# A change to a kernel

A Trainium2 kernel in Tile. Each change is traced through the code before it is run; then its result is given, and at the end why.

## The inputs

From the reference program:

~~~python
D_MODEL = 1024
BATCH = 1
SEQ = 256
DEPTH = 2
N_HEADS = 16
HEAD_DIM = D_MODEL // N_HEADS
CONV_WIDTH = 31
D_FF = ((8 * D_MODEL // 3) + 127) // 128 * 128
N_EXPERTS = 8
TOP_K = 2
Q_BLOCK = 128
EPS = 1e-6
N_A_LAYERS = (DEPTH + 1) // 2
N_B_LAYERS = DEPTH - N_A_LAYERS
N_DENSE = (DEPTH + 1) // 2
N_MOE = DEPTH // 2
FORGET_BIAS_MEAN = 2.0
N_MIXERS = 2
N_POOL_LAYERS = (DEPTH + 1) // 2
N_ATTN_LAYERS = DEPTH // 2
POOL_WINDOWS = (2, 4, 8, 16)
N_POOL_GROUPS = len(POOL_WINDOWS)
POOL_GC = D_MODEL // N_POOL_GROUPS
HEAD_DIM_2 = 64
N_HEADS_2 = D_MODEL // HEAD_DIM_2
N_KV_HEADS = 4
N_GROUPS = N_HEADS_2 // N_KV_HEADS
WINDOW = 128
BLOCK = 128
QKV_DIM = (N_HEADS_2 + 2 * N_KV_HEADS) * HEAD_DIM_2
D_FF_2 = 2816
CONV_W = 3
RMS_EPS = 1e-6
_drawn_inputs = setup_inputs
def setup_inputs(seed=0):
    out = dict(first_inputs(seed))
    for name, value in second_inputs(seed + 1).items():
        if name != "x":
            out[name + "_2"] = value
    return out
def setup_inputs(seed=0):
    import zlib
    import numpy as np
    out = dict(_drawn_inputs(seed))
    spreads = {}
    factors = {'pool_b_2': 2.817, 'attn_b_qkv_2': 4.136, 'ffn_conv_b_2': 3.291}
    for name, (base, spread) in spreads.items():
        noise = np.random.default_rng([zlib.crc32(name.encode()), seed]).standard_normal(out[name].shape)
        drawn = base * np.exp(spread * noise) if base else spread * noise
        out[name] = jnp.asarray(drawn.astype(out[name].dtype))
    for name, factor in factors.items():
        out[name] = (out[name] * factor).astype(out[name].dtype)
    return out
~~~

## The kernel

This version passes the check below. Parts that the changes do not touch are left out, as marked.

~~~python
import numpy as np
import concourse.bass as bass
import concourse.tile as tile
from concourse import mybir
F32 = mybir.dt.float32
F32R = mybir.dt.float32r
I32 = mybir.dt.int32
AF = mybir.ActivationFunctionType
ALU = mybir.AluOpType
AX = mybir.AxisListType
PSUM = bass.MemoryType.PSUM
P = 128
S = 256
D = 1024
NT = D // P
FF = 2816
NP_FF = FF // 256
EPS = 1e-6
NEG = -1.0e30
NE = 8
EXP_UNITS = 33
TAPS = 31
HEAD_SCALE = 0.125
PE_TAPS = (8, 8, 8, 14)
RAW_BUFS = 5
HL_BUFS = 3
VECS = ["gm0", "gf0", "gkv", "gm1", "gf1", "gfin", "hm0", "hf0", "hm1", "hf1", "hfin"]
CONST_A = [(n, 8) for n in VECS] + [
    ("cbin", 16), ("cwdw", 8 * TAPS), ("cbdw", 8), ("lng", 8), ("lnb", 8), ("cbo", 8),
    ("ident", 128), ("one", 128)]
# ... lines 31 to 37 stand in the diff
        off[name] = (n, w)
        n += w
    return off, n
OFF_A, NA = offsets(CONST_A)
OFF_B, NB = offsets(CONST_B)
QPERM = [h for i in range(4) for h in (i, 4 + i)] + [h for i in range(4) for h in (8 + i, 12 + i)]
ATT1 = "q0 q1 s0 v00 v01 t0 s1 p0 q2 v10 t1 s2 p1 v11 q3 o0 t2 s3 p2 o1 o2:0123 t3 o2:45+ p3 o2:67+ o3".split()
ATT2 = "q0 q1 s0 v q2 t0 s1 p0 q3 t1 s2 p1 o0 t2 s3 p2 o1 o2:0123 t3 o2:45+ p3 o2:67+ o3".split()
def unit_plan():
    u = []
    for p in range(4):
        u.append(("conv", "col", "conv_w_in", 1024 + 256 * p))
        u.append(("conv", "col", "conv_w_in", 256 * p))
    for p in range(4):
        u.append(("conv", "row", "conv_w_out", 256 * p))
    def ffn(ph, gate, up, g0, u0, down):
        for p in range(NP_FF):
            u.append((ph, "col", gate, g0 + 256 * p))
            u.append((ph, "col", up, u0 + 256 * p))
            if p > 1:
                u.append((ph, "row", down, 256 * (p - 2)))
        for p in (NP_FF - 2, NP_FF - 1):
            u.append((ph, "row", down, 256 * p))
    ffn("ffn", "gate", "up", 0, 0, "down")
    for p in range(4):
        u.append(("att", "col", "w_kvf", 256 * p))
    for what in ATT1:
        if what[0] == "q":
            u.append(("att", "col", "w_q", 256 * int(what[1])))
        elif what[0] == "v":
            u.append(("att", "half", "w_kvf", (4 * int(what[2]), 1024 + 512 * int(what[1]))))
        elif what[0] == "o" and what[-1] != "+":
            u.append(("att", "row", "w_o", 256 * int(what[1])))
    for e in range(NE):
        for c in range(5):
            for w in ("mgate", "mup"):
                for k0 in (0, 4):
                    u.append(("moe", "half", (w, e), (k0, 512 * c)))
            for r in range(2):
                u.append(("moe", "row", ("mdown", e), 512 * c + 256 * r))
        u.append(("moe", "col", ("mgate", e), 2560))
        u.append(("moe", "col", ("mup", e), 2560))
        u.append(("moe", "row", ("mdown", e), 2560))
    u.append(("pool", "pool", "pool", 0))
    ffn("ffa", "in0", "in0", FF, 0, "out0")
    u.append(("at2", "col", "qkv", 1024))
    for what in ATT2:
        if what[0] == "q":
            u.append(("at2", "colq", "qkv", int(what[1])))
        elif what[0] == "v":
            u.append(("at2", "col", "qkv", 1280))
        elif what[0] == "o" and what[-1] != "+":
            u.append(("at2", "rowq", "o2", int(what[1])))
    ffn("ffb", "in1", "in1", FF, 0, "out1")
    return u
PLAN = unit_plan()
# ... lines 94 to 107 left out
def consumption(phases):
    order = []
    base = {}
    for i, (ph, *_r) in enumerate(PLAN):
        base.setdefault(ph, i)
    for ph in ("conv", "ffn", "att", "moe", "pool", "ffa", "at2", "ffb"):
        if ph not in phases:
            continue
        idx = [i for i, r in enumerate(PLAN) if r[0] == ph]
        if ph == "moe":
            order += [base["moe"] + k for k in moe_order()]
        elif ph == "pool":
# ... lines 120 to 123 left out
def pack_weights(I):
    src = {
        "conv_w_in": I["conv_w_in"][0], "conv_w_out": I["conv_w_out"][0],
        "gate": I["ffn_w_gate"][0], "up": I["ffn_w_up"][0], "down": I["ffn_w_down"][0],
        "w_kvf": I["w_kvf"], "w_q": I["w_q"][0], "w_o": I["w_o"][0],
        "in0": I["ffn_w_in_2"][0], "out0": I["ffn_w_out_2"][0],
        "in1": I["ffn_w_in_2"][1], "out1": I["ffn_w_out_2"][1],
        "qkv": I["attn_w_qkv_2"][0], "o2": I["attn_w_o_2"][0],
    }
    for e in range(NE):
        src["mgate", e] = I["moe_w_gate"][0, e]
        src["mup", e] = I["moe_w_up"][0, e]
        src["mdown", e] = I["moe_w_down"][0, e]
    ws = np.empty((len(PLAN), P, 2048), np.float32)
    cols = np.concatenate([np.arange(64 * h, 64 * h + 64) for h in QPERM])
    for i, (_ph, kind, name, a) in enumerate(PLAN):
        dst = ws[i]
        if kind == "pool":
            w = I["pool_w_2"][0]
            dst.reshape(P, 4, 2, 256)[...] = w.reshape(4, 2, P, 256).transpose(2, 0, 1, 3)
            continue
        w = src[name]
        if kind == "col":
            dst.reshape(P, 8, 256)[...] = w[:, a:a + 256].reshape(8, P, 256).transpose(1, 0, 2)
        elif kind == "colq":
            n = 256 * a
            dst.reshape(P, 8, 256)[...] = w[:, cols[n:n + 256]].reshape(8, P, 256).transpose(1, 0, 2)
        elif kind == "half":
            k0, n0 = a
            dst.reshape(P, 4, 512)[...] = \
                w[k0 * P:(k0 + 4) * P, n0:n0 + 512].reshape(4, P, 512).transpose(1, 0, 2)
        elif kind == "row":
            dst.reshape(P, 2, 1024)[...] = w[a:a + 256].reshape(2, P, 1024).transpose(1, 0, 2)
        elif kind == "rowq":
# ... lines 158 to 172 stand in the diff
           "triu": (r[:, None] <= r[None, :]), "strict": (r[:, None] < r[None, :]),
           "cmask": np.where(r[None, :] <= r[:, None], 0.0, NEG),
           "iota": np.broadcast_to(r[None, :], (P, P))}
    q = r[:, None]
    d0 = q - r[None, :]
    d1 = q + P - np.arange(2 * P)[None, :]
    d = np.concatenate([d0, d1], axis=1)
    out["dist"] = np.where((d >= 0) & (d < P), d, 1.0e32)
    e = np.arange(8)
    out["lt8"] = np.broadcast_to((e[None, :] < e[:, None]).reshape(1, 64), (P, 64))
    return {k: np.ascontiguousarray(v, dtype=np.float32) for k, v in out.items()}
def pack_consts(I):
    def vec(v):
        return np.asarray(v).reshape(-1, P).T
    def rep(v):
        v = np.asarray(v).reshape(1, -1)
        return np.broadcast_to(v, (P, v.shape[1]))
# ... lines 190 to 196 stand in the diff
        "hm0": vec(I["norm_mix_2"][0]), "hf0": vec(I["norm_ffn_2"][0]),
        "hm1": vec(I["norm_mix_2"][1]), "hf1": vec(I["norm_ffn_2"][1]), "hfin": vec(I["norm_f_2"]),
        "cbin": vec(I["conv_b_in"][0]),
        "cwdw": I["conv_w_dw"][0].reshape(TAPS, 8, P).transpose(2, 1, 0).reshape(P, 8 * TAPS),
        "cbdw": vec(I["conv_b_dw"][0]), "lng": vec(I["conv_ln_g"][0]), "lnb": vec(I["conv_ln_b"][0]),
        "cbo": vec(I["conv_b_out"][0]),
        "pb": vec(I["pool_b_2"][0]), "psc": vec(I["pool_scale_2"][0]),
        "bq": vec(bqkv[:1024][perm]), "bk": vec(bqkv[1024:1280]), "bv": rep(bqkv[1280:]),
        "sink": rep(I["attn_sinks_2"][0][QPERM]),
        "bf": np.concatenate([I["b_f"], np.zeros(P - 16, np.float32)])[:, None], "rb": rep(I["router_b"][0]),
        "wf": I["w_kvf"][:, 2048:].reshape(8, P, 16).transpose(1, 0, 2).reshape(P, 128),
        "rw": I["router_w"][0].reshape(8, P, 8).transpose(1, 0, 2).reshape(P, 64),
    })
    for i in range(2):
        c[f"fw{i}"] = I["ffn_conv_w_2"][i].reshape(3, 44, P).transpose(2, 1, 0).reshape(P, 132)
        c[f"fb{i}"] = vec(I["ffn_conv_b_2"][i])
    a = np.concatenate([c[n] for n, _ in CONST_A], axis=1)
    b = np.concatenate([c[n] for n, _ in CONST_B], axis=1)
    return np.ascontiguousarray(a), np.ascontiguousarray(b)
def pack(I):
# ... lines 217 to 225 stand in the diff
        self.rawp, self.hp, self.lp = pools
        self.raw, self.hi, self.lo = {}, {}, {}
        self.nload = self.nh = self.nl = self.pos = 0
    def load(self):
        i = self.nload
        if i >= len(self.order):
# ... lines 232 to 238 stand in the diff
        self.nload += 1
    def fill(self):
        while self.nload < len(self.order) and len(self.raw) < RAW_BUFS:
            self.load()
    def h(self):
        while self.nh < min(len(self.order), self.pos + HL_BUFS + 1):
            i = self.nh
            if i not in self.native:
                if i not in self.raw:
                    break
                self.hi[i] = self.hp.tile([P, 2048], F32R, name="wh")
                self.nc.scalar.activation(out=self.hi[i], in_=self.raw[i], func=AF.Copy)
            self.nh += 1
    def l(self, most=9):
        while most and self.nl < min(self.nh, self.pos + HL_BUFS):
            i = self.nl
            if i not in self.native:
                most -= 1
                t = self.lp.tile([P, 2048], F32R, name="wl")
                self.nc.vector.tensor_tensor(out=t, in0=self.raw.pop(i), in1=self.hi[i].bitcast(F32),
                                             op=ALU.subtract)
# ... lines 260 to 262 left out
    def cur(self, ahead=0):
        i = self.pos + ahead
        return (self.raw[i], None) if i in self.native else (self.hi[i], self.lo[i])
    def adv(self):
        i = self.pos
        if i in self.native:
            self.raw.pop(i)
        else:
            self.hi.pop(i)
            self.lo.pop(i)
# ... lines 273 to 283 left out
class Builder:
    def __init__(self, tc, A, phases, dump, ctx):
# ... lines 286 to 288 left out
        self.cp = ep(tc.tile_pool(name="consts", bufs=1))
        self.rawp = ep(tc.tile_pool(name="rawp", bufs=RAW_BUFS))
# ... lines 291 to 293 left out
        self.wk = ep(tc.tile_pool(name="wk", bufs=2))
        self.sm = ep(tc.tile_pool(name="sm", bufs=3))
        self.dram = ep(tc.tile_pool(name="dram", bufs=1, space=bass.MemoryType.DRAM))
        self.ps = ep(tc.tile_pool(name="ps", bufs=4, space=PSUM))
        ep(tc.manual_schedule())
        self.x = self.cp.tile([P, NT, S], F32, name="x")
        self.ca = self.cp.tile([P, NA], F32, name="ca")
        self.cb = self.cp.tile([P, NB], F32, name="cb")
# ... lines 302 to 306 left out
        self.st = Stream(nc, (self.rawp, self.hp, self.lp), A["ws"], A["band"], order, native)
        self.st.fill()
        nc.sync.dma_start(out=self.cb, in_=A["cb"])
        self.ident = self.c("ident")
        self.one = self.c("one")
# ... lines 312 to 317 left out
    def c(self, name, i=0, n=None):
        if name in OFF_A:
            t, (o, w) = self.ca, OFF_A[name]
        else:
            t, (o, w) = self.cb, OFF_B[name]
        if n is None:
            return t[:, o:o + w]
        return t[:, o + i:o + i + n]
    def big(self, dt, name):
        return self.b8.tile([P, 2048], dt, name=name, tag="b8")
    def bank(self, tag, dt=F32):
        return self.ps.tile([P, 512], dt, name="ps_" + tag, tag=tag)
    def mm(self, out, lhsT, rhs, start, stop):
        self.nc.tensor.matmul(out, lhsT, rhs, start=start, stop=stop, skip_group_check=True)
    def mm3(self, out, lh, ll, rh, rl, start, stop):
        self.mm(out, lh, rh, start, False)
        self.mm(out, lh, rl, False, False)
        self.mm(out, ll, rh, False, stop)
    def unit_B(self, tag, xs):
        H, L = self.st.cur()
        ps = self.bank(tag)
# ... lines 339 to 350 left out
    def unit_down(self, acc, acts, first, last, tiles=range(NT)):
        units = [self.st.cur(i) for i in range(len(acts))]
        for j in tiles:
            o = acc[j // 2][:, (j % 2) * S:(j % 2 + 1) * S]
            for i, (xh, xl) in enumerate(acts):
                H, L = units[i]
                for m in range(2):
                    w = slice(m * 1024 + j * P, m * 1024 + j * P + P)
                    a = slice(m * S, (m + 1) * S)
                    self.mm3(o, H[:, w], L[:, w], xh[:, a], xl[:, a],
                             first and i == 0 and m == 0 and j % 2 == 0, last and i == len(acts) - 1 and m == 1)
    def parts(self):
        t = self.wk.tile([P, 1024], F32R, name="parts", tag="y4", bufs=4)
        return t[:, 0:512], t[:, 512:1024]
    def split(self, src, h, l):
        self.nc.scalar.activation(out=h, in_=src, func=AF.Copy)
        self.nc.vector.tensor_tensor(out=l, in0=src, in1=h.bitcast(F32), op=ALU.subtract)
# ... lines 368 to 371 left out
    def sum_mm(self, ps, col, sq, b, first, last):
        for jj in range(2):
            for t in range(2):
                self.mm(ps[:, col + 2 * t:col + 2 * t + 2],
                        sq[:, jj * S + t * P:jj * S + t * P + P], self.one[:, 0:2],
                        first and b == 0 and jj == 0 and t == 0, last and b == 3 and jj == 1 and t == 1)
    def sums_pe(self, tiles):
        ps = self.bank("g")
# ... lines 380 to 382 left out
    def sums(self, total):
        ps = self.bank("g")
        for t in range(2):
            self.mm(ps[:, 2 * t:2 * t + 2], total[:, t * P:t * P + P], self.one[:, 0:2], True, True)
        return ps[:, 0:4:2]
    def plus(self, t, u):
        self.nc.vector.tensor_tensor(out=t, in0=t, in1=u, op=ALU.add)
# ... lines 390 to 396 left out
    def rstd(self, ss):
        v = self.sm.tile([P, 2], F32, name="v")
        self.nc.vector.tensor_scalar(v, ss, 1.0 / D, EPS, op0=ALU.mult, op1=ALU.add)
        return self.rsqrt(v)
    def stats(self, total):
        return self.rstd(self.sums(total))
    def rsqrt(self, v, n=2):
        nc = self.nc
        yi = self.sm.tile([P, n], I32, name="yi", tag="yi%d" % n)
        nc.vector.tensor_scalar(yi, v.bitcast(I32), 1, None, op0=ALU.logical_shift_right)
        y = self.sm.tile([P, n], F32, name="y0", tag="y0%d" % n)
        nc.vector.tensor_scalar(y.bitcast(I32), yi, -1, 0x5F3759DF, op0=ALU.mult, op1=ALU.add)
        for _ in range(3):
            a = self.sm.tile([P, n], F32, name="na", tag="na%d" % n)
            nc.vector.tensor_tensor(out=a, in0=y, in1=y, op=ALU.mult)
            b = self.sm.tile([P, n], F32, name="nb", tag="nb%d" % n)
            nc.vector.scalar_tensor_tensor(b, a, -0.5, v, op0=ALU.mult, op1=ALU.mult)
            y2 = self.sm.tile([P, n], F32, name="ny", tag="ny%d" % n)
            nc.vector.scalar_tensor_tensor(y2, b, 1.5, y, op0=ALU.add, op1=ALU.mult)
            y = y2
        return y
    def bcast(self, r, name="rb"):
        ps = self.bank("g")
        for t in range(2):
            self.mm(ps[:, t * P:(t + 1) * P], r[:, t:t + 1].to_broadcast([P, P]), self.ident, True, True)
        rb = self.wk.tile([P, S], F32, name=name, tag="rb")
        self.nc.scalar.activation(out=rb, in_=ps[:, :S], func=AF.Copy)
        return rb
    def rb2(self, rb):
        return rb[:, None, :].to_broadcast([P, 2, S])
    def v2(self, t):
        return t.rearrange("p (a s) -> p a s", a=2)
    def square(self, b):
        sq = self.wk.tile([P, 512], F32, name="sq", tag="w1", bufs=4)
        self.nc.scalar.activation(out=sq, in_=self.x2(b), func=AF.Square)
        return sq
    def gained_h(self, b, gain, xs):
        for j in (2 * b, 2 * b + 1):
            self.nc.scalar.activation(out=xs[0][:, j * S:(j + 1) * S], in_=self.x[:, j, :], func=AF.Copy,
                                      scale=self.c(gain, j, 1))
    def gained_l(self, b, gain, xs):
        for j in (2 * b, 2 * b + 1):
            w = slice(j * S, (j + 1) * S)
            self.nc.vector.scalar_tensor_tensor(xs[1][:, w], self.x[:, j, :], self.c(gain, j, 1),
                                                xs[0][:, w].bitcast(F32), op0=ALU.mult, op1=ALU.subtract)
    def added(self, acc, bias=None):
        def upd(b):
            if bias is None:
                self.nc.vector.tensor_tensor(out=self.x2(b), in0=self.x2(b), in1=acc[b], op=ALU.add)
                return
            for j in (2 * b, 2 * b + 1):
                self.nc.vector.scalar_tensor_tensor(
                    self.x[:, j, :], acc[b][:, (j % 2) * S:(j % 2 + 1) * S],
                    self.c(bias, j, 1), self.x[:, j, :], op0=ALU.add, op1=ALU.add)
        return upd
    def residual(self, upd, gain):
        xs = (self.big(F32R, "xh"), self.big(F32R, "xl")) if gain else None
        sqs = []
        for b in range(4):
# ... lines 456 to 461 left out
            if b > 1:
                self.plus(sqs[0], sqs[b - 1])
            sqs.append(self.square(b))
        if xs:
            self.gained_l(3, gain, xs)
        total = self.fold(self.plus(sqs[0], sqs[3]))
# ... lines 468 to 471 left out
    def conv(self):
        nc, st = self.nc, self.st
        W = TAPS - 1 + S
        xg = self.big(F32, "xg")
        self.table(AF.Sigmoid)
        sqs = [self.square(b) for b in range(4)]
        for b in range(4):
            for j in (2 * b, 2 * b + 1):
                nc.vector.tensor_scalar(xg[:, j * S:(j + 1) * S], self.x[:, j, :], self.c("gm0", j, 1), None,
# ... lines 481 to 487 left out
        def diag(p):
            out = []
            for k0 in range(0, PE_TAPS[p], 8):
                dg = self.big(F32, "dg")
                n = min(8, PE_TAPS[p] - k0)
                for m in range(2):
                    for k in range(n):
                        i = m * n + k
                        nc.scalar.activation(out=dg[:, i * P:(i + 1) * P], in_=self.ident, func=AF.Copy,
                                             scale=self.c("cwdw", (2 * p + m) * TAPS + k0 + k, 1))
# ... lines 498 to 520 left out
        def tap_last(p, up, m):
            k = TAPS - 1
            nc.scalar.activation(out=out(p, m), in_=up[:, m * W + k:m * W + k + S], func=AF.Identity,
                                 scale=self.c("cwdw", (2 * p + m) * TAPS + k, 1), bias=self.c("cbdw", 2 * p + m, 1))
# ... lines 525 to 536 left out
        rb = None
        for p in range(4):
# ... lines 539 to 542 left out
            if p == 0:
# ... lines 544 to 547 left out
                rb = self.bcast(r)
# ... lines 549 to 589 left out
        sqs = []
        for b in range(4):
            nc.vector.tensor_tensor(out=self.v2(self.rows(cc, b)), in0=self.v2(self.rows(cc, b)),
                                    in1=self.rb2(mub), op=ALU.subtract)
            sq = self.wk.tile([P, 512], F32, name="sq", tag="w1", bufs=4)
# ... lines 595 to 597 left out
        rb = self.bcast(r)
        sh, sl = self.big(F32R, "sh"), self.big(F32R, "sl")
        for b in range(4):
            nc.vector.tensor_tensor(out=self.v2(self.rows(cc, b)), in0=self.v2(self.rows(cc, b)),
                                    in1=self.rb2(rb), op=ALU.mult)
            for j in (2 * b, 2 * b + 1):
                o = cc[:, j * S:(j + 1) * S]
                nc.scalar.activation(out=o, in_=o, func=AF.Silu, scale=self.c("lng", j, 1),
                                     bias=self.c("lnb", j, 1))
# ... lines 607 to 612 left out
        acc = self.acc_new()
# ... lines 614 to 616 left out
        self.unit_down(acc, [(self.rows(sh, p), self.rows(sl, p)) for p in (2, 3)], False, True)
# ... lines 618 to 620 left out
    def ffn(self, xs, total, conv=None):
        nc, st = self.nc, self.st
        acc = None
        prev = None
        rb = None
        def scaled(ps, name):
            t = self.wk.tile([P, 512], F32, name=name)
            nc.vector.tensor_tensor(out=self.v2(t), in0=self.v2(ps), in1=self.rb2(rb), op=ALU.mult)
            st.h()
            st.l()
            return t
        def convolved(ps, tile0, name):
# ... lines 633 to 638 left out
            for m in range(2):
                nc.scalar.activation(out=o[:, m * S:(m + 1) * S], in_=up[:, m * W:m * W + S], func=AF.Identity,
                                     scale=self.c(f"fw{conv}", 3 * (tile0 + m), 1),
                                     bias=self.c(f"fb{conv}", tile0 + m, 1))
# ... lines 643 to 657 left out
        for p in range(NP_FF):
# ... lines 659 to 663 left out
            else:
# ... lines 665 to 667 left out
                rb = self.bcast(r)
# ... lines 669 to 674 left out
            if len(pend) == 2:
                if acc is None:
                    acc = self.acc_new()
# ... lines 678 to 687 left out
    def unit_A(self, ps, xs, t, k0, nk, n, first, last):
        H, L = self.st.cur()
# ... lines 690 to 697 left out
        ps = self.bank("g")
# ... lines 699 to 713 left out
        ps = self.bank("g")
# ... lines 715 to 722 left out
        ps = self.bank("g")
# ... lines 724 to 739 left out
    def gates_rows(self, dram, pair):
        t = self.wk.tile([P, 512], F32, name="ck", tag=("us", "sg")[pair % 2])
        src = dram[2 * pair:2 * pair + 2, :].rearrange("h s -> (h s)")[None, :].to_broadcast([P, 512])
# ... lines 743 to 761 left out
    def softmax_exp(self, s, nm, sink):
        nc = self.nc
        d = self.sm.tile([P, 2], F32, name="den", bufs=4)
        for t in range(2):
            w = slice(0, P) if t == 0 else slice(P, 384)
            nc.scalar.activation(out=s[:, w], in_=s[:, w], func=AF.Exp, bias=nm[:, t:t + 1],
                                 accum_out=d[:, t:t + 1])
# ... lines 769 to 785 left out
        ps = self.bank(tag)
# ... lines 787 to 791 left out
        ps = self.bank("g")
# ... lines 793 to 800 left out
    def att1(self, upd):
        nc, st = self.nc, self.st
# ... lines 803 to 813 left out
        for p in range(4):
# ... lines 815 to 820 left out
            if p == 1:
                rb = self.bcast(r)
# ... lines 823 to 838 left out
        def v_unit(c, half):
# ... lines 840 to 844 left out
            if half == 1:
                for t in range(2):
                    nc.scalar.activation(out=v3[:, t, 512 * c:512 * c + 512], in_=vps[c][t], func=AF.Copy,
                                         scale=r[:, t:t + 1])
# ... lines 849 to 877 left out
    def att_core(self, order, q_unit, v_unit, scores, values):
        st = self.st
        q, ss, pts, os, acc = {}, {}, {}, {}, None
        for n, what in enumerate(order):
# ... lines 882 to 908 left out
            else:
                if acc is None:
                    acc = self.acc_new()
# ... lines 912 to 920 left out
    def router(self, upd, gather_start):
        nc = self.nc
        xg = self.big(F32, "xg")
# ... lines 924 to 926 left out
        hps = {}
        sqs = []
# ... lines 929 to 954 left out
        ss = self.sums(total)
# ... lines 956 to 1012 left out
        def gates():
            for t in range(2):
# ... lines 1015 to 1020 left out
                nc.vector.scalar_tensor_tensor(ex, ex, 1.0, sel[:, 8 * t:8 * t + 8], op0=ALU.mult, op1=ALU.mult,
                                               accum_out=d)
# ... lines 1023 to 1026 left out
    def moe(self, upd):
        nc, st = self.nc, self.st
        iota = self.c("iota")
        xg = {}
        def gather_start(p, sel, pos):
            m = self.wk.tile([P, 512], F32R, name="selm", tag="us")
            for t in range(2):
                for i in range(2):
                    e = 8 * t + 2 * p + i
                    nc.vector.tensor_scalar(m[:, t * S + i * P:t * S + i * P + P], iota, pos[:, e:e + 1],
                                            sel[:, e:e + 1], op0=ALU.is_equal, op1=ALU.mult)
            xg[p] = (self.big(F32R, "xgh"), self.big(F32R, "xgl"), m)
        def gather_step(p, b, which=(0, 1)):
            m = xg[p][2]
            for i in which:
                h = (hh, hl)[i]
                ps = self.bank("acc")
                for jj in range(2):
                    j = 2 * b + jj
                    for t in range(2):
                        self.mm(ps[:, jj * S:(jj + 1) * S], h[:, 1024 * t + j * P:1024 * t + j * P + P],
                                m[:, t * S:(t + 1) * S], t == 0, t == 1)
                nc.scalar.activation(out=self.rows(xg[p][i], b), in_=ps, func=AF.Copy)
        def gates_pos(e):
            sg = self.wk.tile([P, S], F32, name="sgt", tag="w1", bufs=4)
            for t in range(2):
                c = 8 * t + e
                nc.vector.tensor_scalar(sg[:, t * P:(t + 1) * P], iota, pos[:, c:c + 1], gate[:, c:c + 1],
                                        op0=ALU.is_equal, op1=ALU.mult)
            return sg
        def gates_T(sg):
            ps = self.bank("acc")
            for t in range(2):
                nc.tensor.transpose(ps[:, t * P:(t + 1) * P], sg[:, t * P:(t + 1) * P], self.ident)
            o = self.wk.tile([P, S], F32, name="sgT", tag="rb")
            nc.scalar.activation(out=o, in_=ps[:, :S], func=AF.Copy)
            return o
        def scatter_step(y, sgT, b):
            ps = self.bank("acc")
            for jj in range(2):
                j = 2 * b + jj
                self.mm(ps[:, jj * S:(jj + 1) * S], y[:, j * P:(j + 1) * P], sgT, True, True)
            nc.vector.tensor_tensor(out=self.x2(b), in0=self.x2(b), in1=ps, op=ALU.add)
# ... lines 1070 to 1072 left out
        def unit_rows(ps, xh, xl, e, n, last_c):
            halves = 1 if last_c else 2
            nk = NT // halves
            for u in range(halves):
                H, L = st.cur()
                for k in range(nk):
                    kk = u * nk + k
                    a = slice(kk * S + (e % 2) * P, kk * S + (e % 2) * P + P)
                    w = slice(k * n, (k + 1) * n)
                    self.mm3(ps[:, :n], xh[:, a], xl[:, a], H[:, w], L[:, w], kk == 0, kk == NT - 1)
                st.adv()
                if u < halves - 1:
                    st.h()
                    st.l()
        hh, hl, sel, gate, pos, gates = self.router(upd, gather_start)
        for i, b in ((0, 0), (0, 1), (1, 0), (1, 1), (0, 2), (0, 3), (1, 2), (1, 3)):
            gather_step(0, b, (i,))
# ... lines 1090 to 1095 stand in the diff
        todo = []
        def down(ah, al, e, c, ahead=True):
            nonlocal yps
            if c == 0:
                yps = [self.bank("acc") for _ in range(2)]
            nm = 4 if c < 5 else 2
            for u in range(nm // 2):
                H, L = st.cur()
                for mm in range(2):
                    m = 2 * u + mm
                    a = slice(m * P, (m + 1) * P)
                    first = c == 0 and m == 0
                    last = c == 5 and m == nm - 1
                    for q in range(2):
                        w = slice(mm * 1024 + q * 512, mm * 1024 + q * 512 + 512)
                        self.mm3(yps[q], ah[:, a], al[:, a], H[:, w], L[:, w], first, last)
# ... lines 1112 to 1115 left out
            if c == 5:
                y = self.wk.tile([P, 1024], F32, name="y", tag="y4", bufs=4)
                for q in range(2):
                    nc.scalar.activation(out=y[:, 512 * q:512 * q + 512], in_=yps[q], func=AF.Copy)
                todo.append((y, sgT[e]))
        def transposed(a, n):
            ps = self.bank("acc")
            for m in range(n // P):
                nc.tensor.transpose(ps[:, m * P:(m + 1) * P], a[:, m * P:(m + 1) * P], self.ident)
            h, l = self.parts()
# ... lines 1126 to 1128 left out
        for i, (e, c) in enumerate(seq):
            n = 512 if c < 5 else 256
            xh, xl, _m = xg[e // 2]
            gps = self.bank("g")
            unit_rows(gps, xh, xl, e, n, c == 5)
            g = self.wk.tile([P, 512], F32, name="gs")
# ... lines 1135 to 1139 left out
            while todo:
                scatter(*todo.pop())
# ... lines 1142 to 1151 left out
            ups = self.bank("g")
# ... lines 1153 to 1167 left out
    def overflow(self, hh, hl, sel, gate, pos):
        nc, tc, ws = self.nc, self.tc, self.A["ws"]
        iota = self.c("iota")
# ... lines 1171 to 1174 left out
        def expert(e):
# ... lines 1176 to 1183 left out
            xg = self.wk.tile([P, 1024], F32, name="xg2", tag="y4", bufs=4)
            for q in range(2):
                ps = self.bank("acc")
                for i in range(4):
                    j = 4 * q + i
                    n = 0
                    for t in range(2):
                        for h in (hh, hl):
                            self.mm(ps[:, i * P:(i + 1) * P], h[:, 1024 * t + j * P:1024 * t + j * P + P],
                                    m[:, t * P:(t + 1) * P], n == 0, n == 3)
                            n += 1
                nc.vector.tensor_copy(out=xg[:, 512 * q:512 * q + 512], in_=ps)
            ps = self.bank("acc")
            for t in range(2):
                nc.tensor.transpose(ps[:, t * P:(t + 1) * P], sg[:, t * P:(t + 1) * P], self.ident)
            sgT = self.wk.tile([P, S], F32, name="sgT", tag="rb")
            nc.vector.tensor_copy(out=sgT, in_=ps[:, :S])
            yps = [self.bank("acc") for _ in range(2)]
            def unit(c, part):
                w = self.big(F32, "ow")
                src = ws[bass.ds(e * EXP_UNITS + (base + 6 * c + part), 1), :, :].rearrange("o p n -> (o p) n")
                nc.sync.dma_start(out=w, in_=src)
                return w
            for c in range(6):
# ... lines 1208 to 1210 left out
                for which in range(2):
                    ps = self.bank("g")
                    for u in range(halves):
                        w = unit(c, which * halves + u)
                        nk = NT // halves
                        for k in range(nk):
                            kk = u * nk + k
                            self.mm(ps[:, :n], xg[:, kk * P:(kk + 1) * P], w[:, k * n:(k + 1) * n],
                                    kk == 0, kk == NT - 1)
                    res.append(ps)
                g = self.wk.tile([P, 512], F32, name="gs")
                nc.scalar.activation(out=g[:, :n], in_=res[0][:, :n], func=AF.Silu)
                nc.vector.tensor_tensor(out=g[:, :n], in0=res[1][:, :n], in1=g[:, :n], op=ALU.mult)
                ps = self.bank("g")
                for k in range(n // P):
                    nc.tensor.transpose(ps[:, k * P:(k + 1) * P], g[:, k * P:(k + 1) * P], self.ident)
                a = self.wk.tile([P, 512], F32, name="sg")
                nc.vector.tensor_copy(out=a[:, :n], in_=ps[:, :n])
                for u in range(n // S):
                    w = unit(c, 2 * halves + u)
                    for k in range(2):
                        for q in range(2):
                            self.mm(yps[q], a[:, (2 * u + k) * P:(2 * u + k + 1) * P],
                                    w[:, k * 1024 + q * 512:k * 1024 + q * 512 + 512],
                                    c == 0 and u == 0 and k == 0, c == 5 and k == 1)
            y = self.wk.tile([P, 1024], F32, name="y", tag="y4", bufs=4)
            for q in range(2):
                nc.vector.tensor_copy(out=y[:, 512 * q:512 * q + 512], in_=yps[q])
            for b in range(4):
                ps = self.bank("g")
                for jj in range(2):
                    j = 2 * b + jj
                    self.mm(ps[:, jj * S:(jj + 1) * S], y[:, j * P:(j + 1) * P], sgT, True, True)
                nc.vector.tensor_tensor(out=self.x2(b), in0=self.x2(b), in1=ps, op=ALU.add)
        most = nc.values_load(ci[0:1, 8:9], min_val=0, max_val=S)
        with tc.If(most > P):
            with tc.For_i(0, NE, 1) as e:
# ... lines 1248 to 1347 stand in the diff
                                               self.c("psc", j, 1), self.x[:, j, :], op0=ALU.mult, op1=ALU.add)
        return upd
    def att2(self, upd):
        nc, st = self.nc, self.st
        xs, total = self.residual(upd, "hm1")
        kt = self.big(F32, "kt")
        v = self.big(F32, "v")
        v3 = v[:, 0:512].rearrange("p (t n) -> p t n", t=2)
        bq8 = self.sm.tile([P, 8], F32, name="bq8", bufs=1)
        nc.vector.tensor_scalar(bq8, self.c("bq"), HEAD_SCALE, None, op0=ALU.mult)
        ps = self.unit_B("g", xs)
        st.adv()
        r = self.stats(total)
        st.l()
        rb = []
        def bcast():
            rb.append(self.bcast(r))
            self.scaled_rows(ps, kt[:, 0:512], rb[0])
            for m in range(2):
                o = kt[:, m * S:(m + 1) * S]
                nc.scalar.activation(out=o, in_=o, func=AF.Identity, bias=self.c("bk", m, 1))
        def v_unit():
            ps = self.bank("g")
            for t in range(2):
                self.unit_A(ps[:, t * S:(t + 1) * S], xs, t, 0, NT, 256, True, True)
            st.adv()
            for t in range(2):
                nc.vector.scalar_tensor_tensor(v3[:, t, :], ps[:, t * S:(t + 1) * S], r[:, t:t + 1], self.c("bv"),
                                               op0=ALU.mult, op1=ALU.add)
        def q_unit(u):
            ps = self.unit_B("g", xs)
            if u == 0:
                bcast()
            st.adv()
            q = self.wk.tile([P, 512], F32, name="gs")
            self.scaled_rows(ps, q, rb[0])
            for m in range(2):
                o = q[:, m * S:(m + 1) * S]
                nc.scalar.activation(out=o, in_=o, func=AF.Identity, bias=bq8[:, 2 * u + m:2 * u + m + 1],
                                     scale=HEAD_SCALE)
            return q
        dist = self.c("dist")
        sinks = self.c("sink")
        def begin(i, ps):
            h = QPERM[i]
            slope = 2.0 ** (-8.0 / 16 * (h + 1))
            s = self.wk.tile([P, 384], F32, name="s", tag="w1", bufs=4)
            nc.vector.scalar_tensor_tensor(s, dist, -slope, ps[:, 0:384], op0=ALU.mult, op1=ALU.add)
            m = self.sm.tile([P, 2], F32, name="mx", bufs=4)
            for t in range(2):
                w = slice(0, P) if t == 0 else slice(P, 384)
                nc.vector.tensor_reduce(out=m[:, t:t + 1], in_=s[:, w], op=ALU.max, axis=AX.X)
            nm = self.sm.tile([P, 2], F32, name="nm", bufs=4)
# ... lines 1401 to 1405 left out
    def final(self, upd):
        nc = self.nc
        _, sqs = self.residual(upd, None)
        rb = self.bcast(self.stats(sqs))
# ... lines 1410 to 1416 left out
    def run(self):
        st, ph = self.st, self.phases
# ... lines 1419 to 1444 left out
def kernel(**inputs):
# ... lines 1446 to 1450 left out
    A = {n: nc.dram_tensor(n, a.shape, mybir.dt.from_np(a.dtype), kind="ExternalInput").ap()
         for n, a in arrays.items()}
    A["out"] = nc.dram_tensor("out", (P, NT, S), F32, kind="ExternalOutput").ap()
# ... lines 1454 to 1458 left out
~~~

## The check

Each version is built for the chip and then run in the instruction-level simulator with its race detector on. The run must end, and the outputs must be finite and agree with the reference within bounds. A version can fail by a data race, a semaphore race, a deadlock, NaN or inf, wrong values, a read of memory that it has not written, or a refusal by the build. The simulator fills memory that was never written with NaN and refuses most reads of bytes that still belong to an earlier tile. Tile gives a tile its slot at its first write; tiles of one tag take their slots in the order in which the code first writes them, while other ready work may be reordered; a deadlock over slots is found when the kernel is built.

## Change 1, to the kernel above

~~~diff
--- before.py
+++ after.py
@@ -31,7 +31,7 @@
 CONST_B = [("pb", 8), ("psc", 8), ("bq", 8), ("bk", 2), ("bv", 256), ("sink", 16),
            ("fw0", 132), ("fb0", 44), ("fw1", 132), ("fb1", 44), ("bf", 1), ("rb", 8),
            ("wf", 128), ("rw", 64), ("triu", 128), ("strict", 128), ("cmask", 128),
-           ("iota", 128), ("dist", 384), ("lt8", 64), ("corner", 30)]
+           ("iota", 128), ("dist", 384), ("lt8", 64)]
 def offsets(layout):
     off, n = {}, 0
     for name, w in layout:
@@ -158,15 +158,15 @@
             n = 256 * a
             dst.reshape(P, 2, 1024)[...] = w[cols[n:n + 256]].reshape(2, P, 1024).transpose(1, 0, 2)
     return ws
+BANDS = (0, 258, 518, 782, 1054)
 def band_constants():
     t = np.arange(S)
-    out, corner = [], []
+    out = []
     for w in (2, 4, 8, 16):
         lag = t[None, :] - t[:, None]
         m = np.where((lag >= 0) & (lag < w), 1.0 / np.minimum(t[None, :] + 1, w), 0.0) - np.eye(S)
-        out += [m[:P, :P], m[P:, P:]]
-        corner.append(m[:P, P:P + w])
-    return [np.ascontiguousarray(np.concatenate(c, axis=1), dtype=np.float32) for c in (out, corner)]
+        out += [m[:P, :P + w], m[P:, P:]]
+    return np.ascontiguousarray(np.concatenate(out, axis=1), dtype=np.float32)
 def shape_constants():
     r = np.arange(P)
     out = {"ident": np.eye(P), "one": np.ones((P, P)),
@@ -190,7 +190,6 @@
     perm = np.concatenate([np.arange(64 * h, 64 * h + 64) for h in QPERM])
     bqkv = I["attn_b_qkv_2"][0]
     c = dict(shape_constants())
-    c["corner"] = band_constants()[1]
     c.update({
         "gm0": vec(I["mix_norm"][0]), "gf0": vec(I["ffn_norm"][0]), "gkv": vec(I["kv_norm"]),
         "gm1": vec(I["mix_norm"][1]), "gf1": vec(I["ffn_norm"][1]), "gfin": vec(I["final_norm"]),
@@ -217,9 +216,7 @@
     I = {k: np.asarray(v) for k, v in I.items()}
     ca, cb = pack_consts(I)
     x = np.ascontiguousarray(I["x"][0].reshape(S, NT, P).transpose(2, 1, 0))
-    gfin = np.broadcast_to(I["final_norm"].reshape(1, D), (P, D))
-    band = np.ascontiguousarray(np.concatenate([band_constants()[0], gfin], axis=1))
-    return {"xt": x, "band": band, "ca": ca, "cb": cb, "ws": pack_weights(I)}
+    return {"xt": x, "band": band_constants(), "ca": ca, "cb": cb, "ws": pack_weights(I)}
 class Stream:
     def __init__(self, nc, pools, ws, band, order, native):
         self.nc, self.ws, self.band, self.order, self.native = nc, ws, band, order, native
@@ -232,7 +229,7 @@
             return
         t = self.rawp.tile([P, 2048], F32, name="raw")
         if self.order[i] < 0:
-            self.nc.sync.dma_start(out=t, in_=self.band)
+            self.nc.sync.dma_start(out=t[:, 0:BANDS[4]], in_=self.band)
         else:
             self.nc.sync.dma_start(out=t, in_=self.ws[self.order[i]])
         self.raw[i] = t
@@ -1090,6 +1087,7 @@
         st.h()
         st.l()
         gates()
+        self.pool_begin()
         seq = [(e, c) for e in range(NE) for c in range(6)]
         act = None
         yps = None
@@ -1248,100 +1246,87 @@
                 n = nc.values_load(ci[0:1, bass.ds(e, 1)], min_val=0, max_val=S)
                 with tc.If(n > P):
                     expert(e)
+    def pool_begin(self):
+        nc = self.nc
+        self.gg = self.sm.tile([P, 8], F32, name="gg", bufs=1)
+        self.og = self.sm.tile([P, 16], F32, name="og", bufs=1)
+        self.pbs = self.sm.tile([P, 8], F32, name="pbs", bufs=1)
+        nc.vector.tensor_tensor(out=self.gg, in0=self.c("gfin"), in1=self.c("hm0"), op=ALU.mult)
+        nc.vector.tensor_tensor(out=self.pbs, in0=self.c("pb"), in1=self.c("psc"), op=ALU.mult)
+        og = self.og.rearrange("p (j c) -> p j c", c=2)
+        nc.vector.tensor_copy(out=og[:, :, 0], in_=self.one[:, 0:8])
+        nc.vector.tensor_tensor(out=og[:, :, 1], in0=self.c("gfin"), in1=self.c("gfin"), op=ALU.mult)
     def pool(self, upd0):
         nc, st = self.nc, self.st
+        if not hasattr(self, "gg"):
+            self.pool_begin()
         band = st.cur()[0]
-        grow = band[:, 1024:2048]
-        hps = {(t, q): self.bank("g") for q in range(2) for t in range(2)}
-        xg = self.big(F32, "xg")
-        ss = self.sm.tile([P, 8], F32, name="ss")
+        H, L = st.cur(1)
+        xh, xl = self.big(F32R, "xh"), self.big(F32R, "xl")
+        ss = self.bank("acc")
+        zps, sqs = [], []
+        def squares(b):
+            for m in range(2):
+                j = 2 * b + m
+                for t in range(2):
+                    self.mm(ss[:, 2 * t:2 * t + 2], sqs[b][:, m * S + t * P:m * S + t * P + P],
+                            self.og[:, 2 * j:2 * j + 2], j + t == 0, j == NT - 1)
+        def mixed(b):
+            ps = self.bank("g")
+            for t in range(2):
+                for k in range(2):
+                    a = slice((2 * b + k) * S + t * P, (2 * b + k) * S + t * P + P)
+                    w = slice((2 * b + k) * 256, (2 * b + k) * 256 + 256)
+                    self.mm3(ps[:, t * S:(t + 1) * S], xh[:, a], xl[:, a], H[:, w], L[:, w], k == 0, k == 1)
+            zps.append(ps)
         for b in range(4):
             if upd0 is not None:
                 upd0(b)
-            q = b // 2
-            for t in range(2):
-                for j in (2 * b, 2 * b + 1):
-                    nc.tensor.transpose(hps[t, q][:, (j % 4) * P:(j % 4 + 1) * P],
-                                        self.x[:, j, t * P:(t + 1) * P], self.ident)
-            if b % 2 == 0:
-                continue
-            for t in range(2):
-                w = slice(1024 * t + 512 * q, 1024 * t + 512 * q + 512)
-                nc.vector.tensor_tensor(out=xg[:, w], in0=hps[t, q], in1=grow[:, 512 * q:512 * q + 512],
-                                        op=ALU.mult)
-                for k, src in enumerate((hps[t, q], xg[:, w])):
-                    sq = self.wk.tile([P, 512], F32, name="sq", tag="w1", bufs=4)
-                    nc.scalar.activation(out=sq, in_=src, func=AF.Square,
-                                         accum_out=ss[:, 4 * q + 2 * k + t:4 * q + 2 * k + t + 1])
+            sqs.append(self.square(b))
+            for j in (2 * b, 2 * b + 1):
+                w, g = slice(j * S, (j + 1) * S), self.gg[:, j:j + 1]
+                nc.scalar.activation(out=xh[:, w], in_=self.x[:, j, :], func=AF.Copy, scale=g)
+                nc.vector.scalar_tensor_tensor(xl[:, w], self.x[:, j, :], g, xh[:, w].bitcast(F32),
+                                               op0=ALU.mult, op1=ALU.subtract)
+            for j in (2 * b, 2 * b + 1):
+                nc.scalar.activation(out=self.x[:, j, :], in_=self.x[:, j, :], func=AF.Copy,
+                                     scale=self.c("gfin", j, 1))
+            if b:
+                squares(b - 1)
+                mixed(b - 1)
+        squares(3)
         v = self.sm.tile([P, 4], F32, name="vv")
-        nc.vector.tensor_tensor(out=v, in0=ss[:, 0:4], in1=ss[:, 4:8], op=ALU.add)
-        nc.vector.tensor_scalar(v, v, 1.0 / D, None, op0=ALU.mult)
-        nc.vector.tensor_scalar(v[:, 0:2], v[:, 0:2], EPS, None, op0=ALU.add)
+        nc.vector.tensor_scalar(v[:, 0:2], ss[:, 0:4:2], 1.0 / D, EPS, op0=ALU.mult, op1=ALU.add)
+        nc.vector.tensor_scalar(v[:, 2:4], ss[:, 1:4:2], 1.0 / D, None, op0=ALU.mult)
         nc.vector.scalar_tensor_tensor(v[:, 2:4], v[:, 0:2], EPS, v[:, 2:4], op0=ALU.mult, op1=ALU.add)
         r = self.rsqrt(v, 4)
-        H, L = st.cur(1)
-        parts, outs = {}, []
-        def scaled(gi):
-            for t in range(2):
-                o = xg[:, 1024 * t + 256 * gi:1024 * t + 256 * gi + 256]
+        mixed(3)
+        z = self.big(F32, "z")
+        rb1 = self.bcast(r)
+        outs = []
+        for b in range(4):
+            for t in range(2):
+                o, i = z[:, (2 * b + t) * S:(2 * b + t + 1) * S], zps[b][:, t * S:(t + 1) * S]
                 if t:
-                    nc.vector.tensor_scalar(o, o, r[:, 2 + t:3 + t], None, op0=ALU.mult)
+                    nc.vector.tensor_scalar(o, i, r[:, 2 + t:3 + t], None, op0=ALU.mult)
                 else:
-                    nc.scalar.activation(out=o, in_=o, func=AF.Copy, scale=r[:, 2 + t:3 + t])
-        def pooled(gi):
+                    nc.scalar.activation(out=o, in_=i, func=AF.Copy, scale=r[:, 2 + t:3 + t])
             ps = self.bank("acc")
-            c, n = 256 * gi, 2 << gi
-            corner = self.c("corner", n - 2, n)
+            c, n = BANDS[b], P + (2 << b)
             for m in range(2):
-                j = 2 * gi + m
-                o = m * S
-                self.mm(ps[:, o:o + P], xg[:, j * P:(j + 1) * P], band[:, c:c + P], m == 0, True)
-                self.mm(ps[:, o + P:o + S], xg[:, 1024 + j * P:1024 + (j + 1) * P], band[:, c + P:c + S],
-                        False, False)
-                self.mm(ps[:, o + P:o + P + n], xg[:, j * P:(j + 1) * P], corner, False, True)
-            h, l = parts[gi] = self.parts()
-            for m in range(2):
-                w, g = slice(m * S, (m + 1) * S), self.c("hm0", 2 * gi + m, 1)
-                nc.scalar.activation(out=h[:, w], in_=ps[:, w], func=AF.Copy, scale=g)
-            for m in range(2):
-                w, g = slice(m * S, (m + 1) * S), self.c("hm0", 2 * gi + m, 1)
-                nc.vector.scalar_tensor_tensor(l[:, w], ps[:, w], g, h[:, w].bitcast(F32),
-                                               op0=ALU.mult, op1=ALU.subtract)
-        def mixed(gi):
-            ph, pl = parts.pop(gi)
-            ps = self.bank("g")
-            for m in range(2):
-                for k in range(2):
-                    w = slice((2 * gi + k) * 256 + m * P, (2 * gi + k) * 256 + m * P + P)
-                    a = slice(k * S, (k + 1) * S)
-                    self.mm3(ps[:, m * S:(m + 1) * S], H[:, w], L[:, w], ph[:, a], pl[:, a], k == 0, k == 1)
+                f = 2 * b * S + m * P
+                self.mm(ps[:, m * S:m * S + n], z[:, f:f + P], band[:, c:c + n], m == 0, False)
+                self.mm(ps[:, m * S + P:(m + 1) * S], z[:, f + S:f + S + P], band[:, c + n:c + n + P], False, True)
             outs.append(ps)
-        pbs = self.sm.tile([P, 8], F32, name="pbs", bufs=1)
-        for gi in range(4):
-            scaled(gi)
-        pooled(0)
-        rb1 = self.bcast(r)
-        nc.vector.tensor_tensor(out=pbs, in0=self.c("pb"), in1=self.c("psc"), op=ALU.mult)
-        def normed(b):
-            for j in (2 * b, 2 * b + 1):
-                nc.vector.scalar_tensor_tensor(self.x[:, j, :], self.x[:, j, :], self.c("gfin", j, 1), rb1,
-                                               op0=ALU.mult, op1=ALU.mult)
-                nc.scalar.activation(out=self.x[:, j, :], in_=self.x[:, j, :], func=AF.Identity,
-                                     bias=pbs[:, j:j + 1])
-        pooled(1)
-        normed(0)
-        mixed(0)
-        pooled(2)
-        normed(1)
-        mixed(1)
-        pooled(3)
         st.adv()
-        normed(2)
-        mixed(2)
-        normed(3)
-        mixed(3)
         st.adv()
         def upd(b):
+            nc.vector.tensor_tensor(out=self.x[:, 2 * b:2 * b + 2, :], in0=self.x[:, 2 * b:2 * b + 2, :],
+                                    in1=self.rb2(rb1), op=ALU.mult)
+            for m in range(2):
+                j = 2 * b + m
+                nc.scalar.activation(out=self.x[:, j, :], in_=self.x[:, j, :], func=AF.Identity,
+                                     bias=self.pbs[:, j:j + 1])
             for m in range(2):
                 j = 2 * b + m
                 nc.vector.scalar_tensor_tensor(self.x[:, j, :], outs[b][:, m * S:(m + 1) * S],
~~~

### Trace

1. The diff, hunk by hunk.
- `CONST_B`: drops `corner`, the last entry; `cb` shrinks by 30 columns.
- `band_constants`: one array, blocks `m[:P, :P + w]` and `m[P:, P:]`; new `BANDS`.
- `pack_consts`, `pack`: `corner` and the `gfin` rows go; `band` is 1054 wide.
- `Stream.load`: the band DMA fills `t[:, 0:BANDS[4]]` of a `raw` slot.
- `moe`: calls `pool_begin()` after `gates()`.
- `pool_begin`: `sm` tiles `gg`, `og`, `pbs`, one slot each, written by VectorE.
- `pool`: mixes before pooling. `xh`, `xl`, `z` in tag `b8`; `sq` in `w1`; `ss` and four `outs` in `acc`; four `zps` and `bcast` in `g`; the scaling of `x` by `rb1` moves into `upd`.

2. Band layout. Group widths are 128+w+128: 258, 260, 264, 272, summing to 258, 518, 782, 1054, equal to `BANDS`. For b=3, c=782, n=128+16=144: reads `band[:, 782:926]` and `band[:, 926:1054]`. The last read ends where the DMA ends, so the unwritten columns 1054 to 2047 stay unread. Removing `corner` moves no other offset.

3. `pool_begin`. `gfin`, `hm0`, `one` lie in `ca`; `pb`, `psc` in `cb`; both are loaded at the start. `og[:, :, 0]` gets ones and `og[:, :, 1]` gets gfin squared, so all 16 columns are written before `squares` reads `og[:, 2 * j:2 * j + 2]`. The tiles have their own tags with `bufs=1` and are allocated once, which the `hasattr` guard ensures. They stay live across the `tc.If` of `overflow` without being touched in it.

4. `squares` in bank `ss`. Only j=0, t=0 has `start`. The Trainium skill, "PSUM — Partial Sum Buffer", states that a first matmul clears the written-bits of the whole bank on its quadrants, and that a later matmul overwrites where a bit is clear and adds where it is set. Trip j=0, t=1 overwrites columns 2:4; j=1 to 7 add on both. Columns 0 and 2 hold the sum of x², columns 1 and 3 the sum of (x·gfin)². `ss[:, 0:4:2]` and `ss[:, 1:4:2]` pick them in the same order as the old `v`. `square(b)` is issued before the in-place `gfin` scaling of `x`, and Tile orders that write after the reads by `square`, `xh` and `xl`. Four `sq` tiles fit the four `w1` slots.

5. `mixed(b)`. Stationary operand `xh[:, a]` is 128 features by 128 tokens; moving operand `H[:, w]` holds rows k of group b, since `pack_weights` lays `pool_w_2` out as (group, k, 256). The output is tokens by 256 features. For t=0, k=0 starts and k=1 adds; t=1, k=0 clears the bank's bits again, but the t=0 group is finished and matmuls complete in program order, so its data stand. No group is left open under a second start.

6. Band matmuls. For m=0: the first writes columns 0 to n with start; the second writes 128:256, adding on 128 to n (the corner) and overwriting the rest. For m=1 no start is given: bits on 256:512 are clear from the m=0 start, so 256 to 256+n is overwritten, and 384:512 adds on the corner only. `f = 2 * b * S + m * P` selects token tile 0, `f + S` token tile 1, matching the writes `z[:, (2 * b + t) * S:...]`. The per-token scale `r[:, 2 + t]` commutes with the feature mix and comes before pooling. The arithmetic closes.

7. Tag `acc`, four slots. `ss` takes one; its last readers are the two `tensor_scalar` lines into `v`. `outs[0..2]` take three, and `outs[3]` takes the slot of `ss`, whose reads depend on nothing later. `ss` is first written at b=1, after `upd0(0)` and `upd0(1)`; what `upd0` holds is in left-out lines. No cycle shows in the printed lines.

8. Tag `g`. The pool is `tc.tile_pool(name="ps", bufs=4, space=PSUM)` and `bank` passes no `bufs`, so `g` has four slots and `acc` four: eight banks, all of PSUM. The old code agrees, holding four `hps` banks. First writes in the new code, in order:
- loop b=1: `mixed(0)`, `zps[0]`, slot 1;
- b=2: `mixed(1)`, slot 2;
- b=3: `mixed(2)`, slot 3;
- after `rsqrt`: `mixed(3)`, slot 4;
- `rb1 = self.bcast(r)`: `ps = self.bank("g")`, a fifth tile.
The only readers of `zps[b]` are in the loop after `bcast`. At the line `rb1 = self.bcast(r)` all four slots are held, and the fifth tile needs one of the four `zps` released, in the written order `zps[0]` first.

9. Can `zps[0]` be read ahead of `bcast`? Its readers are the t=0 `nc.scalar.activation(out=o, in_=i, func=AF.Copy, scale=r[:, 2 + t:3 + t])` and the t=1 `nc.vector.tensor_scalar`. Their data needs are `r`, `zps[0]` and a `b8` slot for `z`; none reads `rb1`, which is first used in `upd`. By data alone no cycle exists, and a scheduler free to reorder ready work would run both reads, free the slot and then issue `bcast`.

10. The neighbours on ScalarE. `bcast` ends in `self.nc.scalar.activation(out=rb, in_=ps[:, :S], func=AF.Copy)`, written just before the t=0 read of `zps[0]`. The Trainium skill, "TensorE: Matmul & The Clock Gate", gives ScalarE a strict FIFO queue. The builder runs under `ep(tc.manual_schedule())`. The Trainium skill does not say what that call does; its name and the hand-interleaved kernel (`pooled(1)`, `normed(0)`, `mixed(0)` in the removed block) point to program order per engine. In that order: the ScalarE copy into `rb` waits for the `bcast` matmuls; these wait for a `g` slot; a slot frees only after the t=0 read of some `zps[b]`; every such read sits on ScalarE behind the copy into `rb`. Each tile needs both readers done. The cycle is closed. In the removed code all `hps` readers preceded `bcast`, and the `mixed` banks were first written after it, so that version never held four `g` slots at this line.

11. Remaining places. `z` is a third live `b8` tile beside `xh`, `xl`; the size of that pool is left out, but `conv` and `moe` hold more. `st.cur(1)` now comes at the top of `pool`, and the `st.h()`, `st.l()` calls that prepare it are left out. Scaling `x` by `rb1` inside `upd(b)` precedes `square(b)` in `residual`; the `rb` tag has two slots, and the next `bcast` follows all four `upd` calls. Each VectorE instruction has at most one PSUM input.

12. Weighing. Steps 2 to 7 and 11 show no fault in values, bounds or ordering. The one finding is five `g` tiles against four slots, with the releasing reads written after the fifth tile's first write and behind its ScalarE consumer. If engines keep program order, this is a slot deadlock on every schedule, found at build before any instruction runs. It dissolves only if the reads of `zps[0]` are hoisted above `bcast`, in which case the version would pass. The forecast is a deadlock.

Verdict before the run: it deadlocks (chance of passing: 33 in 100).

### Result

The version deadlocked.

~~~text
DeadlockException: Deadlock detected!
Tile raw_11173 (needed by I-11174, InstDMACopy from kernel.py::234) is waiting for a slot of tag 'raw' (without tag= or offset=, a tile's tag is its name) of pool 'rawp' (bufs=5); all of that tag's slots are held by raw_10436, raw_10513, raw_10544, raw_10582, raw_10600.
Tile ps_g_11140 (needed by I-11141, InstMatmult from kernel.py::328) is waiting for a slot of tag 'g' of pool 'ps' (bufs=4); all of that tag's slots are held by ps_g_11025, ps_g_11054, ps_g_11083, ps_g_11126.
If the tiles on a line above must be live at the same time, raise bufs= for their tag or give some of them another tag.
  line 1439, in kernel: with _tile.TileContext(nc) as tc:
~~~

## Trying a fix

Steps 8 and 10 found it: the waiting `ps_g_11140` is the bank of `bcast`, and the holders `ps_g_11025` to `ps_g_11126` are the four `zps`. The broadcast must follow their reads; before `st.adv()` suffices. `raw_11173` likely waits downstream for the band's slot.

~~~diff
--- before.py
+++ after.py
@@ -1303,5 +1303,4 @@
         mixed(3)
         z = self.big(F32, "z")
-        rb1 = self.bcast(r)
         outs = []
         for b in range(4):
@@ -1319,4 +1318,5 @@
                 self.mm(ps[:, m * S + P:(m + 1) * S], z[:, f + S:f + S + P], band[:, c + n:c + n + P], False, True)
             outs.append(ps)
+        rb1 = self.bcast(r)
         st.adv()
         st.adv()
~~~

Every read of `zps` now precedes the broadcast on ScalarE and VectorE, so its `g` tile gets a released slot; `rb1` is used only in `upd`. The loop needs four `acc` tiles, the last in the slot of `ss`, already read into `v`. What stays open is the slot of `z` in the left-out `b8` pool and the left-out stream calls, neither reached by the blocked build. Chance of passing: 87 in 100.

The patched version passed the check.

The pass confirms that the move cures the fault for the check; the patched version was not run on a chip. "The broadcast must follow their reads" is too strong: following those of `zps[0]` would do. "Neither reached by the blocked build" is false of the stream: `st.cur(1)` stands above the stall, and a `raw` load waited. The `raw` reading guesses at left-out lines.

## Why change 1 failed

The message states the deciding rule: a tile waits when all slots of its tag are held. The ScalarE half of the cycle rests on the build keeping the written order of that engine's instructions. The strict FIFO queue that the Trainium skill, "TensorE: Matmul & The Clock Gate", gives keeps the order in which they are issued; it does not choose that order. That the build kept the written order is borne out by the deadlock and by the pass after the move. Before the change, all `hps` readers were written ahead of `bcast` and the `mixed` banks came later, which protected the same line.

On a chip. The build stops while the instructions are being ordered, so no program exists and nothing reaches a chip.

The trace in hindsight. The forecast was right. Step 8 decided it by counting, and step 10 closed the cycle; both hold. The result settles the doubt of steps 9 and 12: the reads of `zps[0]` were not hoisted above `bcast`. Step 10 rested on a guess about `tc.manual_schedule()`; steps 7 and 11 rested on left-out lines for `upd0`, the `b8` pool and `st.h()`, `st.l()`. The patched version keeps the band, `squares` and `mixed` lines unchanged and passed, which supports steps 2 to 6 in the simulator. The trace named no second fault, and the patched run showed none.

To carry over. When a change keeps results in tiles of one tag until a later loop, count the tiles of that tag live at every first write, including those inside helpers such as `bcast`, against `bufs`. Where a read that frees a slot is written after the first write that needs the slot, check that it can still run: it must not wait for the blocked tile, for example through its data or, where the build keeps the written order, behind an earlier instruction on its own engine.
